# Stick-breaking attention in the token mixer: both heads of a turn stepped together per key block, sums accumulated onto the logits in place, four weight buffers

A Trainium2 kernel in raw Bass, reviewed for correctness before it was run.

## The reference

~~~python
import math
import jax, jax.numpy as jnp
from jax import lax
import numpy as np
D_MODEL = 1024
BATCH = 1
SEQ = 512
DEPTH = 2
SB_HEADS = 8
SB_HEAD_DIM = 64
SB_WIDTH = SB_HEADS * SB_HEAD_DIM
DIFF_HEADS = 4
DIFF_QK_DIM = 64
DIFF_V_DIM = 2 * DIFF_QK_DIM
DIFF_QK_WIDTH = DIFF_HEADS * 2 * DIFF_QK_DIM
DIFF_V_WIDTH = DIFF_HEADS * DIFF_V_DIM
ROPE_THETA = 500000.0
ROT_DIM = DIFF_QK_DIM // 4
Q_BLOCK = 128
IN_COLS = 3 * SB_WIDTH + 2 * DIFF_QK_WIDTH + DIFF_V_WIDTH + 2 * D_MODEL
PEER_HEADS = 8
PEER_N_KEYS = 128
PEER_N_EXPERTS = PEER_N_KEYS * PEER_N_KEYS
PEER_TOPK = 16
PEER_QUERY_DIM = 256
PEER_HALF_DIM = PEER_QUERY_DIM // 2
PEER_CHUNK = 128
NORM_EPS = 1e-6
kernel_name = "hybrid_sb_diffattn_peer_adaln"
def rmsnorm(x, g):
    xf = x.astype(jnp.float32)
    y = xf * lax.rsqrt(jnp.mean(xf * xf, axis=-1, keepdims=True) + NORM_EPS)
    return (y * g.astype(jnp.float32)).astype(x.dtype)
def rope_tables(seq_len):
    pos = jnp.arange(seq_len, dtype=jnp.float32)
    inv_freq = 1.0 / (ROPE_THETA ** (jnp.arange(0, ROT_DIM, 2, dtype=jnp.float32) / ROT_DIM))
    ang = pos[:, None] * inv_freq[None, :]
    return jnp.cos(ang), jnp.sin(ang)
def partial_rope(t, cos, sin):
    tf = t.astype(jnp.float32)
    half = ROT_DIM // 2
    t1 = tf[..., :half]
    t2 = tf[..., half:ROT_DIM]
    rot = jnp.concatenate([t1 * cos - t2 * sin, t2 * cos + t1 * sin], axis=-1)
    return jnp.concatenate([rot, tf[..., ROT_DIM:]], axis=-1).astype(t.dtype)
def stick_breaking_attention(q, k, v):
    B, H, S, d = q.shape
    nb = S // Q_BLOCK
    qb = q.reshape(B, H, nb, Q_BLOCK, d).transpose(2, 0, 1, 3, 4)
    kf = k.astype(jnp.float32)
    vf = v.astype(jnp.float32)
    key_pos = jnp.arange(S)
    scale = 1.0 / math.sqrt(d)
    def block(args):
        qi, i = args
        z = jnp.einsum('bhqd,bhkd->bhqk', qi.astype(jnp.float32), kf) * scale
        q_pos = i * Q_BLOCK + jnp.arange(Q_BLOCK)
        mask = key_pos[None, :] < q_pos[:, None]
        log_fail = jnp.where(mask, jax.nn.log_sigmoid(-z), 0.0)
        after = lax.cumsum(log_fail, axis=3, reverse=True) - log_fail
        w = jnp.where(mask, jnp.exp(jax.nn.log_sigmoid(z) + after), 0.0)
        return jnp.einsum('bhqk,bhkd->bhqd', w, vf)
    out = lax.map(block, (qb, jnp.arange(nb)))
    return out.transpose(1, 2, 0, 3, 4).reshape(B, H, S, d).astype(v.dtype)
def diff_attention(q, k, v, lam):
    B, H, _, S, d = q.shape
    dv = v.shape[-1]
    nb = S // Q_BLOCK
    qb = q.reshape(B, H, 2, nb, Q_BLOCK, d).transpose(3, 0, 1, 2, 4, 5)
    kf = k.astype(jnp.float32)
    vf = v.astype(jnp.float32)
    key_pos = jnp.arange(S)
    scale = 1.0 / math.sqrt(d)
    def block(args):
        qi, i = args
        s = jnp.einsum('bhcqd,bhckd->bhcqk', qi.astype(jnp.float32), kf) * scale
        q_pos = i * Q_BLOCK + jnp.arange(Q_BLOCK)
        mask = key_pos[None, :] <= q_pos[:, None]
        p = jax.nn.softmax(jnp.where(mask, s, -jnp.inf), axis=-1)
        w = p[:, :, 0] - lam * p[:, :, 1]
        return jnp.einsum('bhqk,bhkd->bhqd', w, vf)
    out = lax.map(block, (qb, jnp.arange(nb)))
    return out.transpose(1, 2, 0, 3, 4).reshape(B, H, S, dv).astype(v.dtype)
def token_mixer(h, w_in, gate_b, lam_params, subln_g, w_b_sb, w_b_diff, w_out, cos, sin, lam_init):
    B, S, _ = h.shape
    proj = h @ w_in
    sizes = [SB_WIDTH, SB_WIDTH, SB_WIDTH, DIFF_QK_WIDTH, DIFF_QK_WIDTH, DIFF_V_WIDTH, D_MODEL]
    splits = [int(s) for s in np.cumsum(sizes)]
    sb_q, sb_k, sb_v, d_q, d_k, d_v, g_sb_pre, g_diff_pre = jnp.split(proj, splits, axis=-1)
    def heads(t, n, d):
        return t.reshape(B, S, n, d).transpose(0, 2, 1, 3)
    y_sb = stick_breaking_attention(heads(sb_q, SB_HEADS, SB_HEAD_DIM),
                                    heads(sb_k, SB_HEADS, SB_HEAD_DIM),
                                    heads(sb_v, SB_HEADS, SB_HEAD_DIM))
    y_sb = y_sb.transpose(0, 2, 1, 3).reshape(B, S, SB_WIDTH)
    dq = d_q.reshape(B, S, DIFF_HEADS, 2, DIFF_QK_DIM).transpose(0, 2, 3, 1, 4)
    dk = d_k.reshape(B, S, DIFF_HEADS, 2, DIFF_QK_DIM).transpose(0, 2, 3, 1, 4)
    dq = partial_rope(dq, cos, sin)
    dk = partial_rope(dk, cos, sin)
    lp = lam_params.astype(jnp.float32)
    lam = jnp.exp(jnp.sum(lp[0] * lp[1])) - jnp.exp(jnp.sum(lp[2] * lp[3])) + lam_init
    y_diff = diff_attention(dq, dk, heads(d_v, DIFF_HEADS, DIFF_V_DIM), lam)
    y_diff = rmsnorm(y_diff, subln_g) * (1.0 - lam_init)
    y_diff = y_diff.transpose(0, 2, 1, 3).reshape(B, S, DIFF_V_WIDTH)
    g_sb = jax.nn.sigmoid(g_sb_pre + gate_b[:D_MODEL])
    g_diff = jax.nn.sigmoid(g_diff_pre + gate_b[D_MODEL:])
    merged = g_sb * (y_sb @ w_b_sb) + g_diff * (y_diff @ w_b_diff)
    return merged @ w_out
def peer_mixer(h, wq, subkeys, u, v):
    B, S, D = h.shape
    q = (h @ wq).astype(jnp.float32).reshape(B, S, PEER_HEADS, 2, PEER_HALF_DIM)
    scores = jnp.einsum('bshcd,hcnd->bshcn', q, subkeys.astype(jnp.float32))
    s_top, i_top = lax.top_k(scores, PEER_TOPK)
    cand = s_top[..., 0, :, None] + s_top[..., 1, None, :]
    cand_idx = i_top[..., 0, :, None] * PEER_N_KEYS + i_top[..., 1, None, :]
    cand = cand.reshape(B, S, PEER_HEADS, PEER_TOPK * PEER_TOPK)
    cand_idx = cand_idx.reshape(B, S, PEER_HEADS, PEER_TOPK * PEER_TOPK)
    best, pos = lax.top_k(cand, PEER_TOPK)
    expert_idx = jnp.take_along_axis(cand_idx, pos, axis=-1)
    gates = jax.nn.softmax(best, axis=-1)
    T = B * S
    E = PEER_HEADS * PEER_TOPK
    nc = T // PEER_CHUNK
    hc = h.reshape(nc, PEER_CHUNK, D)
    ic = expert_idx.reshape(nc, PEER_CHUNK, E)
    gc = gates.reshape(nc, PEER_CHUNK, E)
    def chunk(args):
        hh, ii, gg = args
        u_sel = jnp.take(u, ii, axis=0)
        a = jnp.einsum('cd,ced->ce', hh.astype(jnp.float32), u_sel.astype(jnp.float32))
        act = jax.nn.gelu(a, approximate=False) * gg
        v_sel = jnp.take(v, ii, axis=0)
        return jnp.einsum('ce,ced->cd', act, v_sel.astype(jnp.float32))
    out = lax.map(chunk, (hc, ic, gc))
    return out.reshape(B, S, D).astype(h.dtype)
def setup_inputs(seed: int = 0) -> dict:
    key = jax.random.key(seed)
    ks = jax.random.split(key, 20)
    f32 = jnp.float32
    D = D_MODEL
    nrm = lambda k, shape, s: jax.random.normal(k, shape, f32) * s
    return {
        "x": nrm(ks[0], (BATCH, SEQ, D), 1.0),
        "c": nrm(ks[1], (BATCH, D), 1.0),
        "norm1_g": 1.0 + nrm(ks[2], (DEPTH, D), 0.02),
        "norm2_g": 1.0 + nrm(ks[3], (DEPTH, D), 0.02),
        "ada_w": nrm(ks[4], (DEPTH, D, 6 * D), 0.5 * D ** -0.5),
        "ada_b": nrm(ks[5], (DEPTH, 6 * D), 0.02),
        "w_in": nrm(ks[6], (DEPTH, D, IN_COLS), D ** -0.5),
        "gate_b": nrm(ks[7], (DEPTH, 2 * D), 0.02),
        "diff_lambda": nrm(ks[8], (DEPTH, 4, DIFF_QK_DIM), 0.1),
        "diff_subln_g": 1.0 + nrm(ks[9], (DEPTH, DIFF_V_DIM), 0.02),
        "w_branch_sb": nrm(ks[10], (DEPTH, SB_WIDTH, D), SB_WIDTH ** -0.5),
        "w_branch_diff": nrm(ks[11], (DEPTH, DIFF_V_WIDTH, D), DIFF_V_WIDTH ** -0.5),
        "w_out": nrm(ks[12], (DEPTH, D, D), D ** -0.5),
        "peer_wq": nrm(ks[13], (DEPTH, D, PEER_HEADS * PEER_QUERY_DIM), D ** -0.5),
        "peer_subkeys": nrm(ks[14], (DEPTH, PEER_HEADS, 2, PEER_N_KEYS, PEER_HALF_DIM), PEER_HALF_DIM ** -0.5),
        "peer_u": nrm(ks[15], (DEPTH, PEER_N_EXPERTS, D), D ** -0.5),
        "peer_v": nrm(ks[16], (DEPTH, PEER_N_EXPERTS, D), 1.0),
        "final_g": 1.0 + nrm(ks[17], (D,), 0.02),
    }
def reference(x, c, norm1_g, norm2_g, ada_w, ada_b, w_in, gate_b, diff_lambda, diff_subln_g,
              w_branch_sb, w_branch_diff, w_out, peer_wq, peer_subkeys, peer_u, peer_v, final_g):
    S = x.shape[1]
    cos, sin = rope_tables(S)
    c_act = jax.nn.silu(c)
    for i in range(DEPTH):
        lam_init = 0.8 - 0.6 * math.exp(-0.3 * i)
        mod = c_act @ ada_w[i] + ada_b[i]
        shift1, scale1, gate1, shift2, scale2, gate2 = jnp.split(mod[:, None, :], 6, axis=-1)
        h = rmsnorm(x, norm1_g[i]) * (1.0 + scale1) + shift1
        y = token_mixer(h, w_in[i], gate_b[i], diff_lambda[i], diff_subln_g[i],
                        w_branch_sb[i], w_branch_diff[i], w_out[i], cos, sin, lam_init)
        x = x + (gate1 * y).astype(x.dtype)
        h = rmsnorm(x, norm2_g[i]) * (1.0 + scale2) + shift2
        y = peer_mixer(h, peer_wq[i], peer_subkeys[i], peer_u[i], peer_v[i])
        x = x + (gate2 * y).astype(x.dtype)
    return rmsnorm(x, final_g)
_drawn_inputs = setup_inputs
def setup_inputs(seed=0):
    import zlib
    import numpy as np
    out = dict(_drawn_inputs(seed))
    spreads = {}
    factors = {'gate_b': 4.031, 'diff_subln_g': 3.279, 'final_g': 2.872}
    for name, (base, spread) in spreads.items():
        noise = np.random.default_rng([zlib.crc32(name.encode()), seed]).standard_normal(out[name].shape)
        drawn = base * np.exp(spread * noise) if base else spread * noise
        out[name] = __import__('jax').numpy.asarray(drawn.astype(out[name].dtype))
    for name, factor in factors.items():
        out[name] = (out[name] * factor).astype(out[name].dtype)
    return out
~~~

## The kernel before

This version passed the check below.

Parts that the change does not touch are left out, as marked.

~~~python
import math
from contextlib import ExitStack
import numpy as np
import concourse.bass as bass
from concourse import mybir
F32 = mybir.dt.float32
U32 = mybir.dt.uint32
ALU = mybir.AluOpType
ACT = mybir.ActivationFunctionType
AX = mybir.AxisListType
P = 128
D = 1024
KD = D // P
SEQ = 512
CH = SEQ // P
DEPTH = 2
HD = 64
TURNS = 4
MT = D // P
N_KEYS = 128
N_EXPERTS = N_KEYS * N_KEYS
HEADS = 8
TOPK = 16
EPS = 1e-6
ROT = 16
ROPE_THETA = 500000.0
SCALE = 1.0 / math.sqrt(HD)
MOD_BLOCKS = 6 * D // 512
FIRST_BLOCKS = 4
TURN_BLOCKS = MOD_BLOCKS // TURNS
GATE1, SHIFT2, GAIN2, GATE2, SHIFT1, GAIN1 = range(6)
RING = 8
GCH = 2
UNITS = HEADS * GCH
ROWS = 2 * TOPK
DT0 = GCH * P
ND = CH - GCH
NT = ND * P
TILES = N_KEYS
HALF = TILES // 2
STREAM = 4
STREAMED = 2 * TILES
BATCH = 8
P_ACT = 6
NB = NT // BATCH
BLOCKS = 4
G_START = 302
LOWEST = -3.0e38
LAM_INIT = [0.8 - 0.6 * math.exp(-0.3 * i) for i in range(DEPTH)]
IDENT, NEG_UPPER, NEG_ONES, STRICT, NEG_MASK, ROPE_PERM = range(6)
N_CONST = 6
Y_BANK = [6, 0, 6, 0]
OUT_BANK = [0, 2, 4, 0]
TR_BANK = [0, 2, 4, 2]
A_WQKV = 0
A_SOFT = 6144
A_W = 7168
A_QKV = 8192
A_L = 12288
A_P = 16384
A_WT = 18432
A_YN = 19456
A_ROPE = 19712
A_YSB = 20736
A_YD = 22784
A_MERGED = 24832
A_SIG = 28928
A_WOUT = 8192
A_MW = 0
A_ADAW = 24832
A_ACC = 28928
A_BIAS = 30464
A_RING = 0
A_QW = 20736
A_QST = 23040
A_OUT_TMP = 24064
A_ACT = 8192
A_SC0 = 24576
A_STREAM = 24832
A_H2 = 28928
A_Q1 = 30976
A_ONEHOT = 32512
A_TOPK = 33024
A_ADAW2 = 32256
ARENA = 34304
def build(nc, io, out):
    with ExitStack() as ctx:
        def sb(name, shape, dt=F32):
            return ctx.enter_context(nc.sbuf_tensor(name, shape, dt))
        def sem(name):
            return ctx.enter_context(nc.semaphore(name))
        ps = ctx.enter_context(nc.psum_tensor("ps", [P, 8, 512], F32))
# ... lines 93 to 98 left out
        ones = sb("ones", [P, P])
        cos_t = sb("cos_t", [P, SEQ])
        sin_t = sb("sin_t", [P, SEQ])
        c_raw = sb("c_raw", [P, KD])
        c_sig = sb("c_sig", [P, KD])
# ... lines 104 to 121 left out
        yr = sb("yr", [P, CH])
        arena = sb("arena", [P, ARENA])
        def part(at, *dims):
            n = int(np.prod(dims))
            v = arena[:, at:at + n]
            if len(dims) == 2:
                v = v.rearrange("p (a b) -> p a b", a=dims[0])
            if len(dims) == 3:
                v = v.rearrange("p (a b c) -> p a b c", a=dims[0], b=dims[1])
            return v
        w_qkv = part(A_WQKV, 6, KD, P)
        soft = part(A_SOFT, 2, SEQ)
        junk_y = part(A_SOFT, P)
        lam_raw = part(A_W, 4, HD)
        lam_prod = part(A_W + 4 * HD, 2, HD)
        w_att = part(A_W, 2, SEQ)
        qkv = part(A_QKV, 8, SEQ)
        sb_q, sb_k, sb_v, dq_raw, dk_raw, dq, dk, d_v = (qkv[:, n, :] for n in range(8))
        L = part(A_L, 2, CH, SEQ)
        prob = part(A_P, 4, SEQ)
        w_t = part(A_WT, 2, SEQ)
        y_n = part(A_YN, 2, P)
        rope_tmp = part(A_ROPE, 2, SEQ)
        y_sb = part(A_YSB, TURNS, SEQ)
        y_d = part(A_YD, TURNS, SEQ)
        merged = part(A_MERGED, MT, SEQ)
        sig = part(A_SIG, 2, 2, SEQ)
        w_out = part(A_WOUT, KD, D)
        w_m = part(A_MW, 2, 24, P)
        ada_w = [part(at, KD, 256) for at in (A_ADAW, A_ADAW + KD * 256, A_ADAW2)]
        mod_acc = part(A_ACC, TURN_BLOCKS, 512)
        bias0 = part(A_BIAS, TURN_BLOCKS, 512)
        bias_first = part(A_QKV, FIRST_BLOCKS, 512)
        h1 = part(A_L, CH, D)
        out_tmp = part(A_OUT_TMP, 512)
        q_w = part(A_QW, 2, KD + 1, P)
        q_st = part(A_QST, 2, SEQ)
        ring = part(A_RING, RING, D)
        act_t = part(A_ACT, HALF, NT)
# ... lines 161 to 170 left out
        pre = g_row[:, 0:ND * 3 * P].rearrange("p (a b c) -> p a b c", a=ND, b=3)
        pqgT = h_row[:, 0:3 * NT].rearrange("p (a b) -> p a b", a=3)
        at = [A_TOPK]
        def small(*dims):
# ... lines 175 to 204 left out
        x_dram = nc.dram_tensor("x_scratch", (P, CH, D), F32, kind="Internal").ap()
        mod_dram = nc.dram_tensor("mod_scratch", (P, 2, D), F32, kind="Internal").ap()
        S = {n: sem(n) for n in (
# ... lines 208 to 225 left out
        def C(n):
            return const[:, n, :]
        def qcols(kb):
            return SEQ - P * kb
        block = ctx.enter_context(nc.Block())
        @block.sync
        def _(sp):
# ... lines 233 to 258 left out
            with sp.Fori(0, DEPTH) as l:
# ... lines 260 to 270 left out
                with sp.Fori(0, TURNS) as t:
# ... lines 272 to 278 left out
                    def load_w(g):
                        sp.wait_ge(proj[g], i + 1)
                        park()
                        sp.dma_start(w_qkv[:, g], io["w_qkv"][bass.ds(i * 6 + g, 1)]
                                     .rearrange("a p k n -> p (a k) n")).then_inc(w_in[g], 16)
                    for b in range(3):
                        load_w(b)
                        load_turn_half(b)
                    sp.dma_start(bias0[0:1, :, :], io["ada_b"][:, bass.ds(n0 * 512, TURN_BLOCKS * 512)]
                                 .rearrange("a (b n) -> a b n", b=TURN_BLOCKS)).then_inc(S["bias_in"], 16)
                    for g in range(3, 6):
                        load_w(g)
                    for b in range(3, 2 * TURN_BLOCKS):
                        load_turn_half(b)
                load_g(l, 1)
                sp.wait_ge(proj[5], TURNS * l + TURNS + 1)
                park()
                with sp.Fori(0, MT // 2) as m2:
# ... lines 297 to 347 left out
                for ch in range(CH - 1):
                    spill_x(ch)
                sp.wait_ge(S["mod_evac"], MOD_BLOCKS * l + MOD_BLOCKS + FIRST_BLOCKS)
                park()
                sp.dma_start(mod_dram[:, :, :], mod[:, SHIFT1:GAIN1 + 1, :]).then_inc(S["x_out"], 16)
# ... lines 353 to 371 left out
            sp.wait_ge(S["layer_done"], DEPTH + 1)
            park()
            sp.dma_start(g_row[:, :], io["final_g"].partition_broadcast(P)).then_inc(S["g_in"], 16)
            for ch in range(CH):
                sp.wait_ge(S["out_ready"], ch + 1)
                sp.dma_start(out.rearrange("b (c p) d -> p (b c) d", p=P)[:, ch, :], h2[:, ch, :]).then_inc(S["out_done"], 16)
            sp.wait_ge(S["out_done"], 16 * CH)
        @block.tensor
        def _(pe):
            def park():
                pe.sem_inc(S["parked_pe"], 1)
            for g in range(6):
                pe.sem_inc(proj[g], 1)
            for s in range(2):
                pe.sem_inc(m_mm[s], 4)
            pe.sem_inc(S["pv_done"], 2)
            pe.sem_inc(S["y_done"], 2)
            pe.sem_inc(S["sc_done"], 2)
            pe.sem_inc(S["st_used"], STREAM)
            pe.sem_inc(S["a_used"], 2)
            def mod_block(n, slot):
                pe.wait_ge(S["acc_done"], 2 * n + 2)
                pe.wait_ge(S["mod_evac"], n)
                pe.matmul(ps[:, 6, :], ones[:, :], mod_acc[:, slot, :], start=True, stop=True).then_inc(S["mod_mm"], 1)
            def transposes(l, which, ch, h):
                n = l * 2 * CH + which * CH + ch
                pe.wait_ge(S["norm_h"], n + 1)
                for half in range(2):
                    bank = TR_BANK[ch] + half
                    if ch == 3:
                        pe.wait_ge(S["hT_ev"], 2 * n + half - 3)
                    for k in range(4):
                        kk = 4 * half + k
                        last = pe.transpose(ps[:, bank, k * P:(k + 1) * P], h[:, ch, kk * P:(kk + 1) * P], C(IDENT))
                    last.then_inc(S["tr_done"], 1)
            def out_rows(l, c, n):
# ... lines 408 to 413 left out
            def first_query(l):
                pe.wait_ge(S["hT_ev"], 4 * CH * l + 2 * CH + 2)
                for c in range(2):
                    pe.wait_ge(q_in[c], 16 * l * HEADS + 16)
                    for k in range(KD):
                        last = pe.matmul(ps[:, 6 + c, 0:P], q_w[:, c, k, :], hT[:, k, 0:P],
                                         start=(k == 0), stop=(k == KD - 1))
                    last.then_inc(S["query0_done"], 1)
            def first_scores(l):
                for c in range(2):
                    pe.wait_ge(S["qst0_ev"], 2 * l + c + 1)
                    pe.matmul(ps[:, 6 + c, 0:P], q_st[:, c, 0:P], q_w[:, c, KD, :],
                              start=True, stop=True).then_inc(S["sc0_done"], 1)
            def project(i, g, bank):
                pe.wait_ge(w_in[g], 16 * i + 16)
                for k in range(KD):
                    last = pe.matmul(ps[:, bank, :], w_qkv[:, g, k, :], hT[:, k, :], start=(k == 0), stop=(k == KD - 1))
                last.then_inc(proj[g], 1)
            def query(l, head, c):
                n = (l * HEADS + head) * 2 + c
# ... lines 434 to 479 left out
            def gate_maps(l, half):
                with pe.Fori(0, NB // 2) as g:
                    for s in range(2):
# ... lines 483 to 486 left out
                        for t in range(BATCH):
                            last = pe.matmul(ps[:, 6 + s, t * HALF:(t + 1) * HALF], p1[:, s, t * P:(t + 1) * P],
                                             q1[:, s, t * HALF:(t + 1) * HALF], start=True, stop=True)
                        last.then_inc(S["g_done"], 1)
            def value_tiles(l, half):
                pe.wait_ge(S["gm_done"], 2 * NB * l + NB * half + NB + 2)
                for e in range(HALF):
# ... lines 494 to 500 left out
                    last.then_inc(S["st_used"], 1)
            def project_v(g, bank, chunks):
                for c in chunks:
                    for k in range(KD):
                        last = pe.matmul(ps[:, bank, c * P:(c + 1) * P], hT[:, k, c * P:(c + 1) * P],
                                         w_qkv[:, g, k, :], start=(k == 0), stop=(k == KD - 1))
                return last
            def key_products(i, ks):
                for k in ks:
                    last = pe.matmul(ps[:, 1, :], w_qkv[:, 1, k, :], hT[:, k, :], start=(k == 0), stop=(k == KD - 1))
                return last
            def mix(i, last_turn):
                pe.wait_ge(S["dq_ready"], i + 1)
                project(i, 0, 0)
                n0 = FIRST_BLOCKS + TURN_BLOCKS * i
                mod_block(n0, 0)
                pe.wait_ge(w_in[2], 16 * i + 16)
                pe.wait_ge(S["yd_ev"], i + 1)
                project_v(2, 7, range(CH)).then_inc(proj[2], 1)
                mod_block(n0 + 1, 1)
                def piece(u):
                    if u == 0:
                        pe.wait_ge(S["q_ev"], i + 1)
                        project(i, 3, 0)
                    if u == 2:
                        pe.wait_ge(S["k_ev"], i + 1)
                        project(i, 4, 1)
                    if u == 6:
                        pe.wait_ge(w_in[5], 16 * i + 16)
                        pe.wait_ge(S["v_ev"], i + 1)
                        project_v(5, 7, [0])
                    if u == 7:
                        project_v(5, 7, [1]).then_inc(S["dv_mm"], 1)
                    if u == 5:
                        pe.wait_ge(S["dqraw_ev"], i + 1)
                        pe.matmul(ps[:, 0, :], C(ROPE_PERM), dq_raw, start=True, stop=True).then_inc(S["rope_mm"], 1)
                    if u == 6:
                        pe.wait_ge(S["dkraw_ev"], i + 1)
                        pe.matmul(ps[:, 1, :], C(ROPE_PERM), dk_raw, start=True, stop=True).then_inc(S["rope_mm"], 1)
                def logits(u, bank, stop):
                    h, kb = u // CH, CH - 1 - u % CH
                    r = slice(HD * h, HD * h + HD)
                    return pe.matmul(ps[:, bank, 0:qcols(kb)], sb_k[r, kb * P:(kb + 1) * P], sb_q[r, kb * P:SEQ],
                                     start=True, stop=stop)
                for u in range(2 * CH + 2):
                    if u == 1:
                        mod_block(n0 + 2, 2)
                    if u < 2 * CH:
                        if u == 0:
                            pe.wait_ge(S["q_ev"], i + 1)
                            pe.wait_ge(S["k_ev"], i + 1)
                        if u < 2:
                            pe.wait_ge(S["p_exp"], 8 * i + 1)
                        else:
                            pe.wait_ge(S["L_done"], 8 * i + u - 1)
                        logits(u, 2 + u % 2, True).then_inc(S["z_done"], 1)
                        piece(u)
                    if 1 <= u <= 2 * CH:
                        b = u - 1
                        h, kb = b // CH, CH - 1 - b % CH
                        pe.wait_ge(S["L_done"], 8 * i + b + 1)
                        if b < 2:
                            pe.wait_ge(S["wt_ev"], CH * i + 1)
                        else:
                            pe.wait_ge(S["w_exp"], 8 * i + b - 1)
                        bank = 4 + b % 2
                        logits(b, bank, False)
                        last = pe.matmul(ps[:, bank, 0:qcols(kb)], C(NEG_UPPER), L[:, h, kb, 0:qcols(kb)],
                                         start=False, stop=(kb == CH - 1))
                        for kk in range(kb + 1, CH):
                            last = pe.matmul(ps[:, bank, (kk - kb) * P:qcols(kb)], C(NEG_ONES),
                                             L[:, h, kk, 0:qcols(kk)], start=False, stop=(kk == CH - 1))
                        last.then_inc(S["b_done"], 1)
                    if u >= 2:
                        b = u - 2
                        h, kb = b // CH, CH - 1 - b % CH
                        pe.wait_ge(S["w_masked"], 8 * i + b + 1)
                        if b == 0:
                            pe.wait_ge(S["v_ev"], i + 1)
                            pe.wait_ge(S["mod_evac"], n0 + TURN_BLOCKS)
                        pe.matmul(ps[HD * h:HD * h + HD, 6, kb * P:SEQ], sb_v[:, kb * P + HD * h:kb * P + HD * h + HD],
                                  w_att[:, b % 2, 0:qcols(kb)], start=(kb == CH - 1), stop=(kb == 0),
                                  skip_group_check=True).then_inc(S["pv_done"], 1)
                pe.wait_ge(S["dq_ready"], i + 2)
                pe.wait_ge(S["dk_ready"], i + 2)
                for step in range(CH + 3):
                    if step < CH:
                        for c in range(2):
                            v = 2 * step + c
                            if v >= 2:
                                pe.wait_ge(S["p_exp"], 8 * i + v)
                            r = slice(HD * c, HD * c + HD)
                            pe.matmul(ps[:, 2 + c, 0:(step + 1) * P], dq[r, step * P:(step + 1) * P],
                                      dk[r, 0:(step + 1) * P], start=True, stop=True).then_inc(S["s_done"], 1)
                    if step == 0:
                        pe.wait_ge(S["dv_ev"], 2 * i + 1)
                        project_v(5, 7, [2])
                    if step == 1:
                        project_v(5, 7, [3]).then_inc(proj[5], 1)
                    if 2 <= step < CH + 1 and not last_turn:
                        if step == 2:
                            pe.wait_ge(w_in[1], 16 * i + 32)
                        key_products(i + 1, [2 * step - 4])
                    if 1 <= step <= CH:
                        q = step - 1
                        pe.wait_ge(S["dw_done"], CH * i + q + 1)
                        if q < 2:
                            pe.wait_ge(S["w_exp"], 8 * i + 8)
                        else:
                            pe.wait_ge(S["wt_ev"], CH * i + q)
                        for kb in range(q + 1):
                            last = pe.transpose(ps[:, 4 + q % 2, kb * P:(kb + 1) * P],
                                                prob[:, 2 * (q % 2), kb * P:(kb + 1) * P], C(IDENT))
                        last.then_inc(S["wt_done"], 1)
                    if 2 <= step < CH + 1 and not last_turn:
# ... lines 616 to 618 left out
                    if 2 <= step <= CH + 1:
                        q = step - 2
                        pe.wait_ge(S["wt_ev"], CH * i + q + 2)
                        if q == 0:
                            pe.wait_ge(S["ysb_ev"], i + 1)
# ... lines 624 to 630 left out
                    if step == CH + 1 and not last_turn:
                        key_products(i + 1, [7]).then_inc(proj[1], 1)
                    if step >= 3:
                        q = step - 3
# ... lines 635 to 640 left out
            pe.wait_ge(S["const_in"], 4 * 16)
            pe.matmul(ps[:, 7, 0:P], ones[:, :], C(STRICT), start=True, stop=True).then_inc(S["iota_mm"], 1)
            with pe.Fori(0, DEPTH) as l:
                for ch in range(CH):
# ... lines 645 to 700 left out
        def _(act):
# ... lines 702 to 716 left out
            act.activation(c_sig[:, :], c_raw[:, :], ACT.Sigmoid).then_inc(S["c_sig_done"], 1)
            def mod_evac(n, place):
                act.wait_ge(S["mod_mm"], n + 1)
                park()
                act.copy(mod[:, :, :].rearrange("p a d -> p (a d)")[:, bass.ds(place * 512, 512)],
                         ps[:, 6, :]).then_inc(S["mod_evac"], 1)
            def square_sum(ch):
                act.activation(h_row[:, :], x[:, ch, :], ACT.Square, accum_out=ss[:, ch:ch + 1])
# ... lines 725 to 736 left out
            def norm2(l):
                for ch in range(CH):
# ... lines 739 to 741 left out
                    if ch == 1:
                        for c in range(2):
                            act.wait_ge(S["sc0_done"], 2 * l + c + 1)
                            act.copy(sc0[:, c, :], ps[:, 6 + c, 0:P]).then_inc(S["sc0_ev"], 1)
                    if ch < 2:
                        hT_out(l, 1, ch)
                    if ch == 0:
                        for c in range(2):
                            act.wait_ge(S["query0_done"], 2 * l + c + 1)
                            act.copy(q_st[:, c, 0:P], ps[:, 6 + c, 0:P]).then_inc(S["qst0_ev"], 1)
                hT_out(l, 1, 2)
                hT_out(l, 1, 3)
            def stage_query(l, head, c):
                n = (l * HEADS + head) * 2 + c
                act.wait_ge(S["query_done"], n + 1)
                act.wait_ge(S["sc_done"], n + 1)
                act.copy(q_st[:, c, :], ps[:, c, :]).then_inc(S["qst_ev"], 1)
            def stage_scores(l, head):
                if head == 0:
# ... lines 761 to 778 left out
            def gates_t(l, i):
                act.wait_ge(S["td_done"], HEADS * ND * l + 4 * i + 4)
                act.activation(gexp_t, less_t[:, i % 2, :, :], ACT.Exp).then_inc(S["exp_t_done"], 1)
            def gelu_dots(l, j):
                act.wait_ge(S["dots_done"], UNITS * l + j + 1)
# ... lines 784 to 790 left out
            def p_batch(l, half, b):
# ... lines 792 to 798 left out
                act.activation(p1[:, s, 0:P_ACT * P], p1[:, s, 0:P_ACT * P], ACT.Relu, bias=1.0,
                               scale=-1.0).then_inc(S["p_done"], 1)
            def unit_gates(l, j):
                gates(l, j)
                gelu_dots(l, j)
            def u_out(l, half, tile):
# ... lines 805 to 807 left out
                for h in range(2):
                    act.wait_ge(S["ut_done"], 2 * n + h + 1)
                    act.copy(u_turned[:, tile % 2, h * 512:(h + 1) * 512], ps[:, 4 + h, :]).then_inc(S["ut_ev"], 1)
            def act_tile(l, half, tile):
                if tile + 1 < HALF:
# ... lines 813 to 842 left out
                    act_tile(l, 1, tile)
                for b in range(NB):
                    p_batch(l, 1, b)
                    if b == 2:
                        unit_gates(l, 12)
                for j in range(13, UNITS):
                    unit_gates(l, j)
            def mix(i, t):
                act.wait_ge(proj[0], i + 2)
                act.mul(sb_q, ps[:, 0, :], SCALE).then_inc(S["q_ev"], 1)
                n0 = FIRST_BLOCKS + TURN_BLOCKS * i
                mod_evac(n0, TURN_BLOCKS * t)
                act.wait_ge(proj[2], i + 2)
                act.copy(sb_v, ps[:, 7, :]).then_inc(S["v_ev"], 1)
                mod_evac(n0 + 1, TURN_BLOCKS * t + 1)
                for u in range(2 * CH + 1):
                    if u == 1:
                        mod_evac(n0 + 2, TURN_BLOCKS * t + 2)
                    if u < 2 * CH:
                        n = qcols(CH - 1 - u % CH)
                        act.wait_ge(S["z_done"], 8 * i + u + 1)
                        if u >= 2:
                            act.wait_ge(S["L_done"], 8 * i + u - 1)
                        act.activation(soft[:, u % 2, 0:n], ps[:, 2 + u % 2, 0:n], ACT.Abs)
                        act.drain()
                        act.activation(soft[:, u % 2, 0:n], soft[:, u % 2, 0:n], ACT.Exp, scale=-1.0)
                        act.drain()
                        act.activation(soft[:, u % 2, 0:n], soft[:, u % 2, 0:n], ACT.Ln, bias=1.0).then_inc(S["ln_done"], 1)
                    if u == 2:
                        act.wait_ge(proj[3], i + 2)
                        act.mul(dq_raw, ps[:, 0, :], SCALE).then_inc(S["dqraw_ev"], 1)
                    if u == 4:
                        act.wait_ge(proj[4], i + 2)
                        act.copy(dk_raw, ps[:, 1, :]).then_inc(S["dkraw_ev"], 1)
                    if u >= 1:
                        b = u - 1
                        n = qcols(CH - 1 - b % CH)
                        act.wait_ge(S["b_done"], 8 * i + b + 1)
                        act.wait_ge(S["pv_done"], 8 * i + b + 1)
                        act.activation(w_att[:, b % 2, 0:n], ps[:, 4 + b % 2, 0:n], ACT.Exp).then_inc(S["w_exp"], 1)
                act.wait_ge(S["dv_mm"], i + 1)
                act.copy(d_v[:, 0:2 * P], ps[:, 7, 0:2 * P]).then_inc(S["dv_ev"], 1)
                for step in range(CH + 2):
                    if step == 2:
                        act.wait_ge(proj[5], i + 2)
                        act.copy(d_v[:, 2 * P:SEQ], ps[:, 7, 2 * P:SEQ]).then_inc(S["dv_ev"], 1)
                    if step < CH:
                        for c in range(2):
                            v = 2 * step + c
                            n = (step + 1) * P
                            act.wait_ge(S["max_done"], 8 * i + v + 1)
                            if step >= 2:
                                act.wait_ge(S["wt_done"], CH * i + step - 1)
                            act.activation(prob[:, 2 * (step % 2) + c, 0:n], ps[:, 2 + c, 0:n], ACT.Exp,
                                           bias=nmax[:, v:v + 1], accum_out=zsum[:, v:v + 1]).then_inc(S["p_exp"], 1)
                    if 1 <= step <= CH:
                        q = step - 1
                        act.wait_ge(S["wt_done"], CH * i + q + 1)
                        act.wait_ge(S["y_done"], CH * i + q + 1)
                        act.copy(w_t[:, q % 2, 0:(q + 1) * P], ps[:, 4 + q % 2, 0:(q + 1) * P]).then_inc(S["wt_ev"], 1)
                    if step >= 2:
                        q = step - 2
# ... lines 905 to 909 left out
                park()
                act.copy(y_d[:, bass.ds(t, 1), :].rearrange("p a n -> p (a n)"), ps[:, 7, :]).then_inc(S["yd_ev"], 1)
            act.preload_act_table_set("natural_log_exp_and_others")
            for n in range(FIRST_BLOCKS):
                mod_evac(n, MOD_BLOCKS - FIRST_BLOCKS + n)
            act.wait_ge(S["iota_mm"], 1)
            act.copy(iota[:, :], ps[:, 7, 0:P]).then_inc(S["iota_ev"], 1)
            act.wait_ge(S["const_in"], 4 * 16)
            act.wait_ge(S["x_in"], 16)
            with act.Fori(0, DEPTH) as l:
# ... lines 920 to 923 left out
                act.wait_ge(S["lam_summed"], l + 1)
                act.activation(lam_exp[:, :], lam_sum[:, :], ACT.Exp).then_inc(S["lam_exped"], 1)
                with act.Fori(0, TURNS) as t:
                    mix(l * TURNS + t, t)
                with act.Fori(0, MT // 2) as m2:
                    for s in range(2):
                        m = l * MT + m2 * 2 + s
                        act.wait_ge(S["merged_done"], m + 1)
                        for b in range(2):
                            act.wait_ge(m_mm[s], 4 * (l * (MT // 2) + m2) + b + 5)
                            park()
                            act.activation(sig[:, s, b, :], ps[:, 4 * s + b, :], ACT.Sigmoid,
                                           bias=gate_b[:, bass.ds(b * MT + m2 * 2 + s, 1)]).then_inc(S["sig_done"], 1)
                act.preload_act_table_set("natural_log_exp_and_others")
                norm2(l)
                channel_mix(l)
            act.preload_act_table_set("natural_log_exp_and_others")
            act.wait_ge(S["layer_done"], DEPTH + 1)
            for ch in range(CH):
                act.activation(h_row[:, :], x[:, ch, :], ACT.Square, accum_out=ss[:, ch:ch + 1])
                act.drain()
            start_root(root0[:, :], ss[:, :], D).then_inc(S["out_sq"], 1)
        @block.gpsimd
        def _(pool):
            def park():
                pool.sem_inc(S["parked_pool"], 1)
            with pool.Fori(0, DEPTH) as l:
                with pool.Fori(0, TURNS) as t:
                    i = l * TURNS + t
                    for u in range(2 * CH):
                        pool.wait_ge(S["w_exp"], 8 * i + u + 1)
                        park()
                        pool.affine_select(out=w_att[:, u % 2, 0:P], in_=w_att[:, u % 2, 0:P], compare_op=ALU.is_gt,
                                           fill=0.0, base=0, pattern=[[1, P]], channel_multiplier=-1
                                           ).then_inc(S["w_masked"], 1)
                def block(n, table, j):
                    for k in range(TOPK):
                        r = TOPK * n + k
                        pool.wait_ge(S["row_used"], UNITS * ROWS * l + r + 1)
                        park()
                        pool.indirect_dma_start(out=ring[:, r % RING, :], out_offset=None, in_=table,
                                                in_offset=bass.IndirectOffsetOnAxis(ap=idx[:, j % 4, k:k + 1], axis=0)
                                                ).then_inc(row_in[r % RING], 16)
                for j in range(UNITS):
                    pool.wait_ge(S["topk_done"], l * UNITS + j + 1)
                    park()
                    block(max(2 * j - 1, 0), io["u"], j)
                    if j > 0:
# ... lines 972 to 974 left out
        def _(dve):
            def park():
                dve.sem_inc(S["parked_dve"], 1)
            dve.memset(ones[:, :], 1.0)
            dve.memset(eps[:, :], EPS)
            for i in range(DEPTH):
                dve.memset(lam_init[:, i:i + 1], LAM_INIT[i])
                dve.memset(lam_rest[:, i:i + 1], 1.0 - LAM_INIT[i])
                dve.memset(expert0[:, i:i + 1], float(i * N_EXPERTS))
            for name, n in (("layer_done", 1), ("norm_gain", 1), ("dq_ready", 1), ("dk_ready", 1),
                            ("merged_done", 2), ("row_used", RING), ("gm_done", 2), ("g_done", G_START)):
                dve.sem_inc(S[name], n)
            dve.memset(bias_first, 0.0).then_inc(S["zeros_done"], 1)
            dve.wait_ge(S["c_sig_done"], 1)
            dve.tensor_tensor(c_act[:, :], c_sig[:, :], c_raw[:, :], ALU.mult)
            dve.drain().then_inc(S["c_act_done"], 1)
            def mod_acc_block(turn, b, slot, bias):
                for half in range(2):
                    at = 2 * b + half
                    dve.wait_ge(ada_in[at % 3], 16 * (2 * turn + at // 3) + 16)
                    cols = slice(half * 256, half * 256 + 256)
                    acc = mod_acc[:, slot, cols]
                    for k in range(KD):
# ... lines 998 to 1014 left out
            def norm_gain(l, which):
                gain = mod[:, GAIN2 if which else GAIN1, :]
                dve.wait_ge(S["g_in"], 32 * l + 16 * which + 16)
                dve.wait_ge(S["mod_evac"], l * MOD_BLOCKS + (MOD_BLOCKS if which else 0) + FIRST_BLOCKS)
                dve.scalar_tensor_tensor(gain, gain, 1.0, g_row[:, :], ALU.add, ALU.mult).then_inc(S["norm_gain"], 1)
            def norm_rows(ch, which, h):
                shift, gain = (mod[:, SHIFT2, :], mod[:, GAIN2, :]) if which else (mod[:, SHIFT1, :], mod[:, GAIN1, :])
                dve.scalar_tensor_tensor(h[:, ch, :], x[:, ch, :], rstd[:, ch:ch + 1], gain, ALU.mult, ALU.mult)
                dve.drain()
                dve.tensor_tensor(h[:, ch, :], h[:, ch, :], shift, ALU.add).then_inc(S["norm_h"], 1)
            def rope(i, which, raw, dst, bank, done):
                if which:
                    dve.wait_ge(S["dkraw_ev"], i + 1)
                else:
                    dve.wait_ge(S["dqraw_ev"], i + 1)
                dve.tensor_tensor(rope_tmp[:, 0, :], raw, cos_t[:, :], ALU.mult)
                dve.wait_ge(S["rope_mm"], 2 * i + which + 1)
                dve.tensor_tensor(rope_tmp[:, 1, :], ps[:, bank, :], sin_t[:, :], ALU.mult)
                dve.drain()
                dve.tensor_tensor(dst, rope_tmp[:, 0, :], rope_tmp[:, 1, :], ALU.add).then_inc(S[done], 1)
                dve.drain()
            def mix(i, t):
                dve.wait_ge(S["bias_in"], 16 * i + 32)
                for b in range(TURN_BLOCKS):
                    mod_acc_block(i, FIRST_BLOCKS + b, b, bias0[:, b, :])
                    if b == 0:
                        dve.wait_ge(proj[1], i + 2)
                        dve.tensor_copy(sb_k, ps[:, 1, :]).then_inc(S["k_ev"], 1)
                for u in range(2 * CH + 1):
                    if u >= 1:
                        b = u - 1
                        h, kb = b // CH, CH - 1 - b % CH
                        n = qcols(kb)
                        dve.wait_ge(S["ln_done"], 8 * i + b + 1)
                        dve.scalar_tensor_tensor(L[:, h, kb, 0:n], ps[:, 2 + b % 2, 0:n], 0.0, soft[:, b % 2, 0:n],
                                                 ALU.max, ALU.add)
                        dve.drain()
                        dve.tensor_tensor(L[:, h, kb, 0:P], L[:, h, kb, 0:P], C(STRICT), ALU.mult).then_inc(S["L_done"], 1)
                        dve.drain()
                    if u == 6:
                        rope(i, 0, dq_raw, dq, 0, "dq_ready")
                    if u == 7:
                        rope(i, 1, dk_raw, dk, 1, "dk_ready")
                dve.wait_ge(S["pv_done"], 8 * i + 8 + 2)
                dve.tensor_copy(y_sb[:, bass.ds(t, 1), :].rearrange("p a n -> p (a n)"), ps[:, 6, :]).then_inc(S["ysb_ev"], 1)
                for step in range(CH + 3):
                    if step < CH:
                        for c in range(2):
                            v = 2 * step + c
                            dve.wait_ge(S["s_done"], 8 * i + v + 1)
                            dve.tensor_tensor(ps[:, 2 + c, step * P:(step + 1) * P], ps[:, 2 + c, step * P:(step + 1) * P],
                                              C(NEG_MASK), ALU.add)
                            dve.drain()
                            dve.tensor_reduce(nmax[:, v:v + 1], ps[:, 2 + c, 0:(step + 1) * P], AX.X, ALU.max,
                                              negate=True).then_inc(S["max_done"], 1)
                    if 1 <= step <= CH:
                        q = step - 1
                        n = (q + 1) * P
                        p0, p1 = prob[:, 2 * (q % 2), 0:n], prob[:, 2 * (q % 2) + 1, 0:n]
                        dve.wait_ge(S["p_exp"], 8 * i + 2 * q + 3)
                        dve.reciprocal(rz[:, 2 * q:2 * q + 2], zsum[:, 2 * q:2 * q + 2])
                        dve.drain()
# ... lines 1077 to 1341 left out
def lay_out(a):
    L = DEPTH
# ... lines 1344 to 1369 left out
def kernel(**inputs):
# ... lines 1371 to 1376 left out
    for name, a in laid.items():
        a = np.ascontiguousarray(a)
        arrays[f"in_{name}_dram"] = a
        io[name] = nc.dram_tensor(f"in_{name}_dram", a.shape, mybir.dt.from_np(a.dtype), kind="ExternalInput").ap()
    out = nc.dram_tensor("out_dram", (1, SEQ, D), F32, kind="ExternalOutput").ap()
# ... lines 1382 to 1385 left out
~~~

## The change

The stick-breaking part of each turn now walks the four key blocks once and handles both heads at each block, instead of finishing one head before the other. The logits of a block are computed once. ScalarE and VectorE read them, and the negated sums are then accumulated onto the same PSUM bank, so the second logits matmul disappears. Block pairs alternate between banks 2/3 and 4/5, and four weight buffers replace two, the extra pair taken from `h_row`. The projections, rope products and modulation block fill the gaps on TensorE, and ScalarE shares one drain between two heads.

~~~diff
--- before.py
+++ after.py
@@ -133,9 +133,10 @@
         soft = part(A_SOFT, 2, SEQ)
         junk_y = part(A_SOFT, P)
         lam_raw = part(A_W, 4, HD)
         lam_prod = part(A_W + 4 * HD, 2, HD)
-        w_att = part(A_W, 2, SEQ)
+        w_a = part(A_W, 2, SEQ)
+        w_att = [w_a[:, 0, :], w_a[:, 1, :], h_row[:, 0:SEQ], h_row[:, SEQ:2 * SEQ]]
         qkv = part(A_QKV, 8, SEQ)
         sb_q, sb_k, sb_v, dq_raw, dk_raw, dq, dk, d_v = (qkv[:, n, :] for n in range(8))
         L = part(A_L, 2, CH, SEQ)
         prob = part(A_P, 4, SEQ)
@@ -383,9 +384,9 @@
             for g in range(6):
                 pe.sem_inc(proj[g], 1)
             for s in range(2):
                 pe.sem_inc(m_mm[s], 4)
-            pe.sem_inc(S["pv_done"], 2)
+            pe.sem_inc(S["pv_done"], 4)
             pe.sem_inc(S["y_done"], 2)
             pe.sem_inc(S["sc_done"], 2)
             pe.sem_inc(S["st_used"], STREAM)
             pe.sem_inc(S["a_used"], 2)
@@ -517,71 +518,72 @@
                 pe.wait_ge(w_in[2], 16 * i + 16)
                 pe.wait_ge(S["yd_ev"], i + 1)
                 project_v(2, 7, range(CH)).then_inc(proj[2], 1)
                 mod_block(n0 + 1, 1)
-                def piece(u):
-                    if u == 0:
+                def project_half(g, bank, ks):
+                    for k in ks:
+                        last = pe.matmul(ps[:, bank, :], w_qkv[:, g, k, :], hT[:, k, :], start=(k == 0), stop=(k == KD - 1))
+                    return last
+                def logits(p):
+                    kb = CH - 1 - p
+                    if p == 0:
                         pe.wait_ge(S["q_ev"], i + 1)
-                        project(i, 3, 0)
-                    if u == 2:
                         pe.wait_ge(S["k_ev"], i + 1)
-                        project(i, 4, 1)
-                    if u == 6:
-                        pe.wait_ge(w_in[5], 16 * i + 16)
-                        pe.wait_ge(S["v_ev"], i + 1)
-                        project_v(5, 7, [0])
-                    if u == 7:
-                        project_v(5, 7, [1]).then_inc(S["dv_mm"], 1)
-                    if u == 5:
-                        pe.wait_ge(S["dqraw_ev"], i + 1)
-                        pe.matmul(ps[:, 0, :], C(ROPE_PERM), dq_raw, start=True, stop=True).then_inc(S["rope_mm"], 1)
-                    if u == 6:
-                        pe.wait_ge(S["dkraw_ev"], i + 1)
-                        pe.matmul(ps[:, 1, :], C(ROPE_PERM), dk_raw, start=True, stop=True).then_inc(S["rope_mm"], 1)
-                def logits(u, bank, stop):
-                    h, kb = u // CH, CH - 1 - u % CH
-                    r = slice(HD * h, HD * h + HD)
-                    return pe.matmul(ps[:, bank, 0:qcols(kb)], sb_k[r, kb * P:(kb + 1) * P], sb_q[r, kb * P:SEQ],
-                                     start=True, stop=stop)
-                for u in range(2 * CH + 2):
-                    if u == 1:
-                        mod_block(n0 + 2, 2)
-                    if u < 2 * CH:
-                        if u == 0:
-                            pe.wait_ge(S["q_ev"], i + 1)
-                            pe.wait_ge(S["k_ev"], i + 1)
-                        if u < 2:
-                            pe.wait_ge(S["p_exp"], 8 * i + 1)
-                        else:
-                            pe.wait_ge(S["L_done"], 8 * i + u - 1)
-                        logits(u, 2 + u % 2, True).then_inc(S["z_done"], 1)
-                        piece(u)
-                    if 1 <= u <= 2 * CH:
-                        b = u - 1
-                        h, kb = b // CH, CH - 1 - b % CH
-                        pe.wait_ge(S["L_done"], 8 * i + b + 1)
-                        if b < 2:
-                            pe.wait_ge(S["wt_ev"], CH * i + 1)
-                        else:
-                            pe.wait_ge(S["w_exp"], 8 * i + b - 1)
-                        bank = 4 + b % 2
-                        logits(b, bank, False)
+                        pe.wait_ge(S["p_exp"], 8 * i + 1)
+                    elif p == 1:
+                        pe.wait_ge(S["wt_ev"], CH * i + 1)
+                    else:
+                        pe.wait_ge(S["w_exp"], 8 * i + 2 * p - 2)
+                    for h in range(2):
+                        r = slice(HD * h, HD * h + HD)
+                        pe.matmul(ps[:, 2 + 2 * (p % 2) + h, 0:qcols(kb)], sb_k[r, kb * P:(kb + 1) * P],
+                                  sb_q[r, kb * P:SEQ], start=True, stop=True).then_inc(S["z_done"], 1)
+                def sums(p):
+                    kb = CH - 1 - p
+                    for h in range(2):
+                        bank = 2 + 2 * (p % 2) + h
+                        pe.wait_ge(S["L_done"], 8 * i + 2 * p + h + 1)
                         last = pe.matmul(ps[:, bank, 0:qcols(kb)], C(NEG_UPPER), L[:, h, kb, 0:qcols(kb)],
-                                         start=False, stop=(kb == CH - 1))
+                                         start=False, stop=(kb == CH - 1), skip_group_check=True)
                         for kk in range(kb + 1, CH):
                             last = pe.matmul(ps[:, bank, (kk - kb) * P:qcols(kb)], C(NEG_ONES),
-                                             L[:, h, kk, 0:qcols(kk)], start=False, stop=(kk == CH - 1))
+                                             L[:, h, kk, 0:qcols(kk)], start=False, stop=(kk == CH - 1),
+                                             skip_group_check=True)
                         last.then_inc(S["b_done"], 1)
-                    if u >= 2:
-                        b = u - 2
-                        h, kb = b // CH, CH - 1 - b % CH
-                        pe.wait_ge(S["w_masked"], 8 * i + b + 1)
-                        if b == 0:
-                            pe.wait_ge(S["v_ev"], i + 1)
-                            pe.wait_ge(S["mod_evac"], n0 + TURN_BLOCKS)
+                def values(p):
+                    kb = CH - 1 - p
+                    if p == 0:
+                        pe.wait_ge(S["v_ev"], i + 1)
+                        pe.wait_ge(S["mod_evac"], n0 + TURN_BLOCKS)
+                    pe.wait_ge(S["w_masked"], 8 * i + 2 * p + 2)
+                    for h in range(2):
                         pe.matmul(ps[HD * h:HD * h + HD, 6, kb * P:SEQ], sb_v[:, kb * P + HD * h:kb * P + HD * h + HD],
-                                  w_att[:, b % 2, 0:qcols(kb)], start=(kb == CH - 1), stop=(kb == 0),
+                                  w_att[2 * (p % 2) + h][:, 0:qcols(kb)], start=(kb == CH - 1), stop=(kb == 0),
                                   skip_group_check=True).then_inc(S["pv_done"], 1)
+                logits(0)
+                logits(1)
+                project(i, 3, 0)
+                mod_block(n0 + 2, 2)
+                sums(0)
+                pe.wait_ge(w_in[4], 16 * i + 16)
+                project_half(4, 1, range(0, 4))
+                logits(2)
+                project_half(4, 1, range(4, KD)).then_inc(proj[4], 1)
+                sums(1)
+                pe.wait_ge(S["dqraw_ev"], i + 1)
+                pe.matmul(ps[:, 0, :], C(ROPE_PERM), dq_raw, start=True, stop=True).then_inc(S["rope_mm"], 1)
+                values(0)
+                logits(3)
+                pe.wait_ge(w_in[5], 16 * i + 16)
+                project_v(5, 7, [0])
+                sums(2)
+                pe.wait_ge(S["dkraw_ev"], i + 1)
+                pe.matmul(ps[:, 1, :], C(ROPE_PERM), dk_raw, start=True, stop=True).then_inc(S["rope_mm"], 1)
+                values(1)
+                project_v(5, 7, [1]).then_inc(S["dv_mm"], 1)
+                sums(3)
+                values(2)
+                values(3)
                 pe.wait_ge(S["dq_ready"], i + 2)
                 pe.wait_ge(S["dk_ready"], i + 2)
                 for step in range(CH + 3):
                     if step < CH:
@@ -854,33 +856,41 @@
                 mod_evac(n0, TURN_BLOCKS * t)
                 act.wait_ge(proj[2], i + 2)
                 act.copy(sb_v, ps[:, 7, :]).then_inc(S["v_ev"], 1)
                 mod_evac(n0 + 1, TURN_BLOCKS * t + 1)
-                for u in range(2 * CH + 1):
-                    if u == 1:
-                        mod_evac(n0 + 2, TURN_BLOCKS * t + 2)
-                    if u < 2 * CH:
-                        n = qcols(CH - 1 - u % CH)
-                        act.wait_ge(S["z_done"], 8 * i + u + 1)
-                        if u >= 2:
-                            act.wait_ge(S["L_done"], 8 * i + u - 1)
-                        act.activation(soft[:, u % 2, 0:n], ps[:, 2 + u % 2, 0:n], ACT.Abs)
-                        act.drain()
-                        act.activation(soft[:, u % 2, 0:n], soft[:, u % 2, 0:n], ACT.Exp, scale=-1.0)
-                        act.drain()
-                        act.activation(soft[:, u % 2, 0:n], soft[:, u % 2, 0:n], ACT.Ln, bias=1.0).then_inc(S["ln_done"], 1)
-                    if u == 2:
-                        act.wait_ge(proj[3], i + 2)
-                        act.mul(dq_raw, ps[:, 0, :], SCALE).then_inc(S["dqraw_ev"], 1)
-                    if u == 4:
-                        act.wait_ge(proj[4], i + 2)
-                        act.copy(dk_raw, ps[:, 1, :]).then_inc(S["dkraw_ev"], 1)
-                    if u >= 1:
-                        b = u - 1
-                        n = qcols(CH - 1 - b % CH)
-                        act.wait_ge(S["b_done"], 8 * i + b + 1)
-                        act.wait_ge(S["pv_done"], 8 * i + b + 1)
-                        act.activation(w_att[:, b % 2, 0:n], ps[:, 4 + b % 2, 0:n], ACT.Exp).then_inc(S["w_exp"], 1)
+                def soften(p):
+                    n = qcols(CH - 1 - p)
+                    for h in range(2):
+                        act.wait_ge(S["z_done"], 8 * i + 2 * p + h + 1)
+                        if p >= 1:
+                            act.wait_ge(S["L_done"], 8 * i + 2 * p + h - 1)
+                        act.activation(soft[:, h, 0:n], ps[:, 2 + 2 * (p % 2) + h, 0:n], ACT.Abs)
+                    act.drain()
+                    for h in range(2):
+                        act.activation(soft[:, h, 0:n], soft[:, h, 0:n], ACT.Exp, scale=-1.0)
+                    act.drain()
+                    for h in range(2):
+                        act.activation(soft[:, h, 0:n], soft[:, h, 0:n], ACT.Ln, bias=1.0).then_inc(S["ln_done"], 1)
+                def weigh(p):
+                    n = qcols(CH - 1 - p)
+                    for h in range(2):
+                        act.wait_ge(S["b_done"], 8 * i + 2 * p + h + 1)
+                        act.wait_ge(S["pv_done"], 8 * i + 2 * p + h + 1)
+                        act.activation(w_att[2 * (p % 2) + h][:, 0:n], ps[:, 2 + 2 * (p % 2) + h, 0:n],
+                                       ACT.Exp).then_inc(S["w_exp"], 1)
+                soften(0)
+                soften(1)
+                act.wait_ge(proj[3], i + 2)
+                act.mul(dq_raw, ps[:, 0, :], SCALE).then_inc(S["dqraw_ev"], 1)
+                mod_evac(n0 + 2, TURN_BLOCKS * t + 2)
+                weigh(0)
+                soften(2)
+                act.wait_ge(proj[4], i + 2)
+                act.copy(dk_raw, ps[:, 1, :]).then_inc(S["dkraw_ev"], 1)
+                weigh(1)
+                soften(3)
+                weigh(2)
+                weigh(3)
                 act.wait_ge(S["dv_mm"], i + 1)
                 act.copy(d_v[:, 0:2 * P], ps[:, 7, 0:2 * P]).then_inc(S["dv_ev"], 1)
                 for step in range(CH + 2):
                     if step == 2:
@@ -952,9 +962,9 @@
                     i = l * TURNS + t
                     for u in range(2 * CH):
                         pool.wait_ge(S["w_exp"], 8 * i + u + 1)
                         park()
-                        pool.affine_select(out=w_att[:, u % 2, 0:P], in_=w_att[:, u % 2, 0:P], compare_op=ALU.is_gt,
+                        pool.affine_select(out=w_att[u % 4][:, 0:P], in_=w_att[u % 4][:, 0:P], compare_op=ALU.is_gt,
                                            fill=0.0, base=0, pattern=[[1, P]], channel_multiplier=-1
                                            ).then_inc(S["w_masked"], 1)
                 def block(n, table, j):
                     for k in range(TOPK):
@@ -1039,24 +1049,23 @@
                     mod_acc_block(i, FIRST_BLOCKS + b, b, bias0[:, b, :])
                     if b == 0:
                         dve.wait_ge(proj[1], i + 2)
                         dve.tensor_copy(sb_k, ps[:, 1, :]).then_inc(S["k_ev"], 1)
-                for u in range(2 * CH + 1):
-                    if u >= 1:
-                        b = u - 1
-                        h, kb = b // CH, CH - 1 - b % CH
-                        n = qcols(kb)
-                        dve.wait_ge(S["ln_done"], 8 * i + b + 1)
-                        dve.scalar_tensor_tensor(L[:, h, kb, 0:n], ps[:, 2 + b % 2, 0:n], 0.0, soft[:, b % 2, 0:n],
+                for p in range(CH):
+                    kb = CH - 1 - p
+                    n = qcols(kb)
+                    for h in range(2):
+                        dve.wait_ge(S["ln_done"], 8 * i + 2 * p + h + 1)
+                        dve.scalar_tensor_tensor(L[:, h, kb, 0:n], ps[:, 2 + 2 * (p % 2) + h, 0:n], 0.0, soft[:, h, 0:n],
                                                  ALU.max, ALU.add)
-                        dve.drain()
+                    dve.drain()
+                    for h in range(2):
                         dve.tensor_tensor(L[:, h, kb, 0:P], L[:, h, kb, 0:P], C(STRICT), ALU.mult).then_inc(S["L_done"], 1)
-                        dve.drain()
-                    if u == 6:
+                    dve.drain()
+                    if p == 2:
                         rope(i, 0, dq_raw, dq, 0, "dq_ready")
-                    if u == 7:
-                        rope(i, 1, dk_raw, dk, 1, "dk_ready")
-                dve.wait_ge(S["pv_done"], 8 * i + 8 + 2)
+                rope(i, 1, dk_raw, dk, 1, "dk_ready")
+                dve.wait_ge(S["pv_done"], 8 * i + 8 + 4)
                 dve.tensor_copy(y_sb[:, bass.ds(t, 1), :].rearrange("p a n -> p (a n)"), ps[:, 6, :]).then_inc(S["ysb_ev"], 1)
                 for step in range(CH + 3):
                     if step < CH:
                         for c in range(2):
~~~

## The check

The check is the build for the chip, then a run in the instruction-level simulator with its race detector on. The run must end, and the outputs must be finite and agree with the reference within bounds. The ways it can end:

A. it passes
B. a data race: two accesses to the same memory (SBUF, PSUM or DRAM) that nothing orders, a PSUM bank conflict among them
C. a semaphore race: a wait that different increments can meet, or an increment or clear that is not ordered with a wait and can change what the wait sees
D. deadlock or hang: instructions wait on each other for ever, whether the build finds the cycle, the simulator stops, or the run times out
E. NaN or inf turns up in an output or on the way
F. wrong values: finite, but they differ from the reference by more than the check allows
G. a read of memory that was never written or still holds another tile's data, or an access out of bounds
H. the build refuses the kernel: no space, an operand or instruction that the hardware rules do not allow, or a check of the builder such as low-precision accumulation
I. the chip stops the program with an error

## The review, before the run

Unit number is b = 2p+h, with block kb = 3-p.

**PSUM banks 2 to 5.**
- `logits(0)` writes banks 2/3 after `p_exp >= 8*i+1`, which covers the previous turn's last softmax read. `logits(1)` writes banks 4/5 after `wt_ev >= CH*i+1`, which covers the last `w_t` copy.
- At a layer's first turn the norm transposes used these banks. The projections read all of `hT`, so those banks were evacuated first.
- `sums(p)` waits for `L_done` 8i+2p+h+1. VectorE gives that after both bank reads and a drain, and VectorE itself waited on `ln_done`, which follows the Abs reads.
- `weigh` waits for `b_done`.
- `logits(2)` waits for `w_exp` 8i+2 and `logits(3)` for 8i+4, exactly `weigh(0)` and `weigh(1)`.
- The later score matmuls in banks 2/3 have no wait of their own for v < 2. TensorE has already passed `w_masked >= 8i+8`, so `weigh(2)` is over. The transposes into 4/5 still wait for `w_exp` 8i+8.

**Accumulating onto read logits.** The `start=True` logits set the written bits over 0:qcols(kb). No other start touches that bank before `sums(p)`. Reading does not alter the bits, so `start=False` adds. The closed group is covered by `skip_group_check=True`.

**Bank 6 values.** Both heads' groups are now open together, with starts at kb=3 on partitions 0-63 and 64-127. The Trainium skill's PSUM page says a start clears bits per bank and 32-partition quadrant, so head 1's start leaves head 0's bits alone. Columns 256:384 are clear at kb=2 and are overwritten, while 384:512 accumulate. `mod_evac >= n0+3` frees the bank beforehand.

**Weight buffers.** `w_att[2*(p%2)+h]` equals the Pool's `w_att[u % 4]`. With `pv_done` seeded to 4, the wait 8i+b+1 means unit b-4 was consumed. VectorE's final wait became 8i+8+4, matching the seed.

**`h_row`.** Square writes all of it from a D-wide row, so both 512-column halves fit. Its visible users are the norm squares and `pqgT` in the expert stage. The norm1 squares precede the mix in ScalarE order, with drains between. The norm2 squares follow a chain through `w_masked`, `values`, the y products and the residual. A hidden user inside the mix would break this, but none is visible.

**`soft`.** `soften(p)` waits for `L_done` 8i+2p+h-1, exactly the read of (p-1, h). That count also implies both earlier Ln writes finished.

**Banks 0, 1, 7.**
- Project 3 into bank 0 follows `q_ev`; project 4 into bank 1 follows `k_ev`. Both waits are in `logits(0)`.
- The two halves of project 4 are separated only by work in other banks.
- The rope products wait for `dqraw_ev` and `dkraw_ev`.
- `project_v(5, 7, [0])` follows the `v_ev` wait in `values(0)`.
- `w_in[3]`, `w_in[4]` and `w_in[5]` are all awaited, and each `proj` gets one increment per turn.

**Deadlock.**
- `weigh(0)` needs `proj[3]`, `mod_mm` and `sums(0)`, all issued before `logits(2)` waits.
- `weigh(1)` needs `proj[4]` and `sums(1)`, both before `logits(3)`.
- `weigh(2)` needs `values(0)`; `weigh(3)` needs `values(1)` and `sums(3)`. All precede the matching `values` waits.
- VectorE's first rope at p == 2 needs the product issued after `sums(1)`. The second follows p = 3, after the dk product. No cycle.

**Numerics.** z minus the inclusive sum of softplus is unchanged. L for kk > kb comes from earlier p. Column widths agree: qcols(kb)-(kk-kb)·128 = qcols(kk).

Counts per turn of `z_done`, `ln_done`, `L_done`, `b_done`, `w_exp`, `w_masked` and `pv_done` remain 8, so later turns line up.

The least trusted places are `h_row` as a borrowed buffer and the interleaved value groups in bank 6.

A 88%, B 4%, C 1%, D 2%, E 1%, F 2%, G 1%, H 1%, I 0%.

Forecast: A

## The result

The version passed the check. It also gave the right result on a Trainium2 chip.

## Which parts matter

Each of these was run through the same check:

- the change without its part at lines 1043 to 1058 (from `for u in range(2 * CH + 1):`) of the kernel before: read memory that it had not written, or went out of bounds ("RuntimeError: Attempt to read data for sbuf tensor arena (id: 36) accessed memory that's partially uninitialized")

## Why

The change renumbers the units. Count b used to mean head b//4, block 3-b%4; it now means b = 2p+h, head h, block kb = 3-p. Each semaphore that counts these units still advances by eight per turn, so every engine must agree on that meaning.

**The run with a part left out.** With VectorE's loop at lines 1043 to 1058 kept in its old form, the check stopped on a read of `arena` that was partly uninitialised. The numbers fit.
- The second `ln_done` now means head 1 of block 3, for which ScalarE wrote `soft[:, 1, 0:128]`.
- The old loop takes its b = 1 for head 0, block 2, and reads `soft[:, b % 2, 0:n]` with n = 256.
- `soften(1)` cannot write that slot yet, because its head 1 waits for `L_done` 8i+2, which this same VectorE step would give.
- Columns 128:256 are therefore still unwritten in the first turn.

The semaphore counts alone would have let the run go on. The new loop takes `n = qcols(kb)` from p, as `soften` does, so reader and writer agree.

**Accumulation onto the logits.** `logits(p)` starts the bank over 0:qcols(kb), and `sums(p)` adds with `start=False` after `pe.wait_ge(S["L_done"], 8 * i + 2 * p + h + 1)`. VectorE signals after a drain that follows both heads' reads, and it started only after ScalarE's `ln_done`, so both readers have finished with the raw logits. TensorE starts nothing else in that bank in between. Summing before those reads would have spoiled softplus (not run).

**Reuse of banks 2 to 5.** `logits(2)` waits for `w_exp` 8i+2 and `logits(3)` for 8i+4: exactly `weigh(0)` and `weigh(1)`, the last readers. A count lower by one would let head 1's bank be overwritten while ScalarE may still read it (not run).

**Four weight buffers.** ScalarE and TensorE index `w_att[2 * (p % 2) + h]`, and the Pool engine indexes `w_att[u % 4]`; with u = 2p+h these agree. The seed of 4 on `pv_done` makes `weigh` wait for the unit four earlier. VectorE's last wait moved with it to `8 * i + 8 + 4`. Left at +2, it would have allowed the `y_sb` copy after six of the eight products, with both `values(3)` matmuls outstanding (not run).

**Bank 6.** Both heads' groups are open together, each started at block 3. Head 0 writes partitions 0-63 and head 1 writes 64-127, so they share no 32-partition quadrant. The Trainium skill's PSUM page says a start clears bits only in the quadrants written. Later blocks overwrite their new 128 columns and add to the rest.

**Gap fillers.** `weigh(0)` stands behind `proj[3]` and the third `mod_evac`. TensorE issues that projection, that block and `sums(0)` before `logits(2)` waits on `weigh(0)`, so no cycle forms there.

**`h_row`.** In the lines shown, ScalarE's norm squares and the expert stage's `pqgT` also use it. The norm2 squares come after ScalarE's waits on `wt_done`, whose transposes TensorE issues after `values(3)`.

**Not settled.** Only the VectorE part was left out in a run. The seeds, the bank waits and the `h_row` choice rest on reading and on the whole version passing. The uses of `h_row` in the lines left out cannot be checked here.

## On a chip

A simulator pass leaves open whether a chip, with its own timing, keeps bank accesses apart and treats the written-bits of two groups open in one bank as modelled; the Trainium skill's PSUM page says broken bits give wrong numbers with no error. Here the version also gave the right result on a Trainium2 chip. Nothing shown says whether it became faster.

## The review in hindsight

The forecast was right. The deciding step was fixing the numbering first, "Unit number is b = 2p+h, with block kb = 3-p", and then checking waits and indices against it: `w_exp` 8i+2 and 8i+4 before the bank reuse, the seed of 4 against 8i+8+4, and `w_att[u % 4]` against `w_att[2*(p%2)+h]`.

One check was left implicit. The review says VectorE "waited on `ln_done`, which follows the Abs reads", and its width check, "qcols(kb)-(kk-kb)·128 = qcols(kk)", concerns only the sums. It never states that VectorE reads as many columns of `soft` as ScalarE wrote for the same count. The run with the old VectorE loop failed on just that agreement. The lines are there: `soften` takes n from `qcols(CH - 1 - p)`, and VectorE from `qcols(kb)` with `kb = CH - 1 - p`.

It ranked `h_row` and bank 6 as least trusted. No run shown tests either by itself.

## What to carry to other kernels

When the order of loop units changes, a semaphore can keep its totals while some of its counts come to stand for different units. For every consumer, work out which buffer, slot and column range a given count now means, and compare it with what the producer wrote for that count. In the run shown, one engine left in the old order met its wait and then read columns nobody had written. Where two accumulation groups, each with its own start, are open in one PSUM bank, check that they share no 32-partition quadrant.
